# A change to a kernel

A Trainium2 kernel in Tile for eight cores. Each change is traced through the code before it is run; then its result is given, and at the end why.

## The inputs

From the reference program:

~~~python
D_MODEL = 1024
BATCH = 1
SEQ = 512
DEPTH = 2
N_A = DEPTH // 2
N_B = DEPTH - N_A
CONV_WIDTH = 3
N_HEADS = 8
HEAD_DIM = 64
V_DIM = 2 * HEAD_DIM
D_FF = 4 * D_MODEL
Q_BLOCK = 128
EPS = 1e-6
NEG_INF = -1e30
kernel_name = "yoco_shortconv_diffattn_trunk"
_drawn_inputs = setup_float32
def setup_float32(seed: int = 0) -> dict:
    key = jax.random.key(0)
    ks = jax.random.split(key, 24)
    f32 = jnp.float32
    def nrm(k, shape, scale):
        return jax.random.normal(k, shape, f32) * scale
    def gain(k, shape):
        return 1.0 + 0.02 * jax.random.normal(k, shape, f32)
    D = D_MODEL
    return {
        "x": jax.random.normal(ks[0], (BATCH, SEQ, D), f32),
        "a_norm": gain(ks[1], (N_A, D)),
        "a_w_in": nrm(ks[2], (N_A, D, 3 * D), D ** -0.5),
        "a_conv": nrm(ks[3], (N_A, CONV_WIDTH, D), CONV_WIDTH ** -0.5),
        "a_w_out": nrm(ks[4], (N_A, D, D), D ** -0.5),
        "kv_norm": gain(ks[5], (D,)),
        "w_kv": nrm(ks[6], (D, N_HEADS * 2 * HEAD_DIM + N_HEADS * V_DIM), D ** -0.5),
        "k_norm": gain(ks[7], (HEAD_DIM,)),
        "b_norm": gain(ks[8], (N_B, D)),
        "w_q": nrm(ks[9], (N_B, D, N_HEADS * 2 * HEAD_DIM), D ** -0.5),
        "q_norm": gain(ks[10], (N_B, HEAD_DIM)),
        "lam_q1": nrm(ks[11], (N_B, HEAD_DIM), 0.1),
        "lam_k1": nrm(ks[12], (N_B, HEAD_DIM), 0.1),
        "lam_q2": nrm(ks[13], (N_B, HEAD_DIM), 0.1),
        "lam_k2": nrm(ks[14], (N_B, HEAD_DIM), 0.1),
        "sub_norm": gain(ks[15], (N_B, V_DIM)),
        "w_o": nrm(ks[16], (N_B, N_HEADS * V_DIM, D), (N_HEADS * V_DIM) ** -0.5),
        "mlp_norm": gain(ks[17], (DEPTH, D)),
        "w_up": nrm(ks[18], (DEPTH, D, D_FF), D ** -0.5),
        "w_down": nrm(ks[19], (DEPTH, D_FF, D), D_FF ** -0.5),
    }
def setup_float32(seed=0):
    import zlib
    import numpy as np
    out = dict(_drawn_inputs(seed))
    spreads = {}
    factors = {'kv_norm': 6.849,
     'k_norm': 8.0,
     'b_norm': 8.0,
     'q_norm': 8.0,
     'lam_k1': 3.357,
     'lam_q2': 3.85,
     'lam_k2': 5.641,
     'sub_norm': 8.0,
     'mlp_norm': 2.83}
    for name, (base, spread) in spreads.items():
        noise = np.random.default_rng([zlib.crc32(name.encode()), seed]).standard_normal(out[name].shape)
        drawn = base * np.exp(spread * noise) if base else spread * noise
        out[name] = __import__('jax').numpy.asarray(drawn.astype(out[name].dtype))
    for name, factor in factors.items():
        out[name] = (out[name] * factor).astype(out[name].dtype)
    return out
def setup_inputs():
    return {k: jnp.asarray(v).astype(jnp.bfloat16) for k, v in setup_float32(0).items()}
~~~

## The kernel

This version passes the check below.

~~~python
import math
from concourse import mybir
import concourse.bass as bass
ALU = mybir.AluOpType
AF = mybir.ActivationFunctionType
AX = mybir.AxisListType
BF = mybir.dt.bfloat16
F32 = mybir.dt.float32
FP = mybir.dt.float16
CORES = ("core_a", "core_b", "hbm")
GROUPS = [list(range(8))]
EPS = 1e-6
LAM_INIT = 0.8 - 0.6 * math.exp(-0.3 * 1)
NEG = -1e30
Q = 4
T = 128
D = 1024
RSC = 2.0 ** -4
BIAS = 4.0
WINDOW = 0.12
BANKS = 8
def input_shard_spec():
    return {
        "a_w_out": (None, None, CORES),
        "w_q": (None, None, CORES),
        "w_o": (None, None, CORES),
        "w_up": (None, None, CORES),
        "w_down": (None, CORES, None),
    }
class Step:
    __slots__ = ("eng", "dur", "r", "w", "banks", "fn", "q", "lat", "lp", "start", "end", "pre", "idx")
class Plan:
    def __init__(self):
        self.steps = []
    def add(self, eng, dur, r, w, fn, q=0, banks=(), lat=0.1, pre=0.0):
        s = Step()
        s.eng, s.dur, s.r, s.w, s.banks, s.fn, s.q, s.lat, s.pre = eng, dur, list(r), list(w), list(banks), fn, q, lat, pre
        s.start = s.end = None
        s.idx = len(self.steps)
        self.steps.append(s)
    def order(self):
        steps = self.steps
        writer = {}
        for s in steps:
            for k in s.w:
                assert k not in writer, k
                writer[k] = s
        deps = [[writer[k] for k in s.r] for s in steps]
        users = [[] for _ in steps]
        for s in steps:
            for d in deps[s.idx]:
                users[d.idx].append(s)
        touch = {}
        for s in steps:
            for b in s.banks:
                touch.setdefault(b, []).append(s)
        def path(s):
            if s.lp is None:
                s.lp = s.pre + s.dur + s.lat + max([path(u) for u in users[s.idx]], default=0.0)
            return s.lp
        for s in steps:
            s.lp = None
        for s in reversed(steps):
            path(s)
        prio = [s.lp + BIAS * (Q - 1 - s.q) for s in steps]
        free = {}
        bank_free = [0.0] * BANKS
        bank_of = {}
        left = [len(d) for d in deps]
        ready = [s for s in steps if left[s.idx] == 0]
        est = [0.0] * len(steps)
        done = []
        INF = 1e9
        while ready:
            cand = []
            for s in ready:
                t = max(est[s.idx], free.get(s.eng, 0.0))
                new = [b for b in s.banks if b not in bank_of]
                if new:
                    t = max(t, min(bank_free))
                if t < INF:
                    cand.append((t, -prio[s.idx], s))
            assert cand, "no bank"
            t0, _, s0 = min(cand, key=lambda c: (c[0], c[1]))
            t, _, s = min((c for c in cand if c[2].eng == s0.eng and c[0] <= t0 + WINDOW), key=lambda c: (c[1], c[0]))
            ready.remove(s)
            for b in s.banks:
                if b not in bank_of:
                    i = min(range(BANKS), key=lambda j: (bank_free[j] > t, -bank_free[j] if bank_free[j] <= t else 0))
                    bank_of[b] = i
                    bank_free[i] = INF
            s.start, s.end = t, t + s.dur
            free[s.eng] = s.end
            done.append(s)
            for b in s.banks:
                if all(x.start is not None for x in touch[b]):
                    bank_free[bank_of[b]] = max(x.end + x.lat for x in touch[b])
            for u in users[s.idx]:
                est[u.idx] = max(est[u.idx], s.end + s.lat + u.pre)
                left[u.idx] -= 1
                if left[u.idx] == 0:
                    ready.append(u)
        assert len(done) == len(steps)
        self.span = max(s.end for s in steps)
        return sorted(steps, key=lambda s: (s.start, s.idx))
def kernel(tc, ins, outs):
    nc = tc.nc
    pid = nc.partition_id()
    V, S, PE, G, SP = nc.vector, nc.scalar, nc.tensor, nc.gpsimd, nc.sync
    own = bass.ds(pid * 128, 128)
    P = Plan()
    with tc.sbuf_pool(name="const", bufs=1) as cp, \
         tc.sbuf_pool(name="wts", bufs=1) as wp, \
         tc.sbuf_pool(name="act", bufs=1) as ap, \
         tc.psum_pool(name="ps", bufs=BANKS) as pp:
        def bank(dt=F32):
            return pp.tile([128, 512 if dt == F32 else 1024], dt, name="bank", tag="bank")
        def per_q(nm, shape, dt, tag=None):
            return [ap.tile(shape, dt, name=f"{nm}{q}", **({"tag": f"{tag}{q}"} if tag else {})) for q in range(Q)]
        def kp(src):
            return src.rearrange("(k p) f -> p k f", p=128)
        xr = per_q("xr", [128, D], BF, tag="xr")
        win = wp.tile([128, 8, 3, 128], BF, name="win", tag="win")
        wo_a = wp.tile([128, 8, 128], BF, name="wo_a")
        wo_b = wp.tile([128, 8, 128], BF, name="wo_b")
        wup = [wp.tile([128, 8, 512], BF, name=f"wup{l}") for l in range(2)]
        wdn = [wp.tile([128, 4, D], BF, name=f"wdn{l}") for l in range(2)]
        wqkvf = wp.tile([128, 8, 384], FP, name="wqkvf")
        rowsN = cp.tile([8, 128], BF, name="rowsN")
        rowsA = cp.tile([8, 128], BF, name="rowsA")
        rowsB = cp.tile([32, 128], BF, name="rowsB")
        lamr = cp.tile([1, 4, 64], BF, name="lamr")
        SYNC = mybir.DependencyInfo(mybir.DependencyClass.Sync, mybir.DependencyReason.DATA)
        gates = {}
        def dma(out, in_, gate=None, eng=None):
            i = (eng or SP).dma_start(out=out, in_=in_)
            if gate is not None:
                tc.add_manual_dep(i.ins, gates[gate].ins.name, SYNC, reason="load order")
        ident = cp.tile([128, 128], FP, name="ident")
        identb = cp.tile([128, 128], BF, name="identb")
        identf = cp.tile([128, 128], F32, name="identf")
        maskn = cp.tile([128, 128], BF, name="maskn")
        onesb = cp.tile([128, 1], BF, name="onesb")
        onesr = cp.tile([1, 128], F32, name="onesr")
        zeros = cp.tile([128, 512], BF, name="zeros")
        epst = cp.tile([128, 1], F32, name="epst")
        gainN = cp.tile([128, 8], F32, name="gainN")
        gainA = cp.tile([128, 8], F32, name="gainA")
        gainB = cp.tile([128, 32], F32, name="gainB")
        qg = cp.tile([128, 2], F32, name="qg")
        subg = cp.tile([128, 1], F32, name="subg")
        neglam = cp.tile([128, 1], F32, name="neglam")
        lp = cp.tile([1, 2, 64], F32, name="lp")
        l2 = cp.tile([1, 2], F32, name="l2")
        l3 = cp.tile([1, 1], F32, name="l3")
        G_A = {"mlp0": gainA[:, 0:1], "mlp1": gainA[:, 1:2], "c0": gainA[:, 2:3], "c1": gainA[:, 3:4], "c2": gainA[:, 4:5]}
        u = ap.tile([128, 2 + Q * T], F32, name="u")
        kT = ap.tile([128, Q * T], FP, name="kT")
        vt = ap.tile([128, Q, 128], FP, name="vt")
        junk = [ap.tile([128, D], BF, name=f"junk{i}") for i in range(2)]
        xn = per_q("xn", [128, D], FP, tag="xn")
        xnT = per_q("xnT", [128, 8, T], FP, tag="xnT")
        ms0, lnx, r0, ir0, eph = (per_q(n, [128, 1], F32) for n in ("ms0_", "lnx", "r0_", "ir0_", "eph"))
        R0 = per_q("R0_", [128, T], F32)
        x0T = per_q("x0T", [128, T], FP)
        xg = [per_q(f"xg{i}_", [128, T], F32) for i in range(2)]
        vs, y, bs = per_q("vs", [128, T], F32, tag="vs"), per_q("y", [128, T], F32, tag="y"), per_q("bs", [128, T], F32)
        gmine, gall = per_q("gmine", [128, T], FP), per_q("gall", [128, 8, T], FP)
        XDT = (FP, FP, BF)
        xm = [per_q(f"xm{i}_", [128, T], XDT[i]) for i in range(3)]
        xa = [per_q(f"xa{i}_", [128, 8, T], XDT[i]) for i in range(3)]
        sq_ = [per_q(f"sq{i}_", [128, T], BF) for i in range(3)]
        sm_ = [per_q(f"ssm{i}_", [128, 1], F32) for i in range(3)]
        sa = [per_q(f"ssa{i}_", [128, 8, 1], F32) for i in range(3)]
        msx = [per_q(f"msx{i}_", [128, 1], F32) for i in range(3)]
        res = [per_q("res0_", [128, T], F32), xm[1], per_q("res2_", [128, T], F32)]
        PDT = (FP, BF)
        pa = [per_q(f"pa{i}_", [128, 8, T], PDT[i]) for i in range(2)]
        omine, oall = per_q("omine", [128, T], FP), per_q("oall", [128, 8, T], FP)
        xo = per_q("xo", [128, T], FP)
        fm, fa = per_q("fm", [128, 128], BF), per_q("fa", [128, 8, 128], BF)
        shared = [t for grp in (gall, oall, fa, *xa, *sa, *pa) for t in grp]
        late = {}
        def new(key, shape, dt, tag=None):
            nm = "_".join(str(k) for k in key)
            late[key] = ap.tile(shape, dt, name=nm, **({"tag": tag} if tag else {}))
            return late[key]
        NX = 11 * Q
        with tc.collective(replica_groups=GROUPS, shared_outs=[t[:] for t in shared], sems=NX) as cc:
            sems = list(cc.sems)
            def exchange(dst, src, pat="R p f -> S p R f", a2a=False):
                s = sems.pop()
                n = cc.remote_dma_broadcast_einops(dst[:], src[:], remote_sem=s,
                                                   **({"rearrange": pat} if a2a else {"repeat": pat}))
                cc.wait_inc(s, n, acquire=[dst[:]])
            def pe(dur, r, w, fn, q, banks):
                P.add("PE", dur, r, w, fn, q, banks, lat=0.12)
            def act(dur, r, w, fn, q, banks=()):
                P.add("ACT", dur, r, w, fn, q, banks, lat=0.15)
            def dve(dur, r, w, fn, q, banks=()):
                P.add("DVE", dur, r, w, fn, q, banks, lat=0.1)
            def xch(r, w, fn, q, small=False):
                P.add("X", 0.03 if small else 0.75, r, w, fn, q, lat=0.3, pre=0.5)
            def ld(dur, r, w, fn, q=0):
                P.add("X", dur, r, w, fn, q, lat=1.1, pre=1.15)
            B = {}
            E = mybir.EngineType
            region = tc.manual_schedule(engines={E.PE, E.Activation, E.DVE, E.Pool})
            region.__enter__()
            V.memset(rowsA[:], 0.0)
            V.memset(rowsB[:], 0.0)
            V.memset(epst[:], EPS)
            S.dma_start(out=rowsN[:], in_=ins["a_norm"][0].rearrange("(k p) -> k p", p=128))
            for b in range(3):
                SP.dma_start(out=xr[b][:], in_=ins["x"][0, b * 128:(b + 1) * 128, :])
            for j in (1, 2, 0):
                SP.dma_start(out=win[:, :, j, :], in_=kp(ins["a_w_in"][0][:, bass.ds(pid * 128 + j * 1024, 128)]))
                if j == 1:
                    SP.dma_start(out=rowsA[0:2, :], in_=ins["mlp_norm"][:, own])
                    SP.dma_start(out=rowsA[2:5, :], in_=ins["a_conv"][0][:, own])
            SP.dma_start(out=xr[3][:], in_=ins["x"][0, 384:512, :])
            SP.dma_start(out=wo_a[:], in_=kp(ins["a_w_out"][0]))
            S.preload_act_table_set("natural_log_exp_and_others")
            V.memset(identf[:], 1.0)
            G.affine_select(out=identf[:], in_=identf[:], pattern=[[-1, 128]], compare_op=ALU.is_equal, fill=0.0,
                            base=0, channel_multiplier=1)
            V.memset(zeros[:], 0.0)
            V.memset(maskn[:], 0.0)
            V.memset(onesb[:], 1.0)
            V.memset(onesr[:], 1.0)
            V.memset(u[:, 0:2], 0.0)
            V.memset(qg[:], 0.0)
            V.tensor_copy(out=identb[:], in_=identf[:])
            V.tensor_copy(out=ident[:], in_=identf[:])
            G.affine_select(out=maskn[:], in_=maskn[:], pattern=[[-1, 128]], compare_op=ALU.is_ge, fill=NEG,
                            base=0, channel_multiplier=1)
            wb = bank()
            for _ in range(9):
                PE.matmul(wb[:], lhsT=zeros[:, 0:128], rhs=zeros[:], start=True, stop=True)
            for key, t in (("x0", 2.8), ("x1", 3.6), ("x2", 4.5), ("x3", 9.9), ("wc", 6.2), ("wv", 7.7), ("wb", 9.15),
                           ("rowsN", 3.0), ("rowsA", 6.5), ("woa", 11.4)):
                P.add("at_" + key, 0.0, [], [key], None, 0, lat=t)
            P.add("PE", 5.0, [], ["warm"], None, 0, lat=0.0)
            def rows_T(key, out, rows, n):
                def f():
                    B[key] = bank(BF)
                    PE.transpose(B[key][:, 0:n], rows[:], identb[0:n, 0:n])
                pe(0.07, [key, "warm"], [key + "t"], f, 0, [key])
                act(0.06, [key + "t"], [key + "g"], lambda: S.copy(out[:], B[key][:, 0:n]), 0, [key])
            rows_T("rowsN", gainN, rowsN, 8)
            rows_T("rowsA", gainA, rowsA, 8)
            def load(key, out, in_, dur, gate=None):
                ld(dur, [gate] if gate else ["woa_q"], [key], lambda: dma(out, in_, gate))
            P.add("at_woa_q", 0.0, [], ["woa_q"], None, 0, lat=9.1)
            UG = {0: [None, None, None, ("g", 0)], 1: [("pm", 0, 0, 1), ("pm", 0, 0, 1), ("pm", 0, 1, 1), ("pm", 0, 1, 1)]}
            DG = {0: [("g", 1), ("g", 1), ("g", 2), ("xm", 0, 0)], 1: [("xm", 1, 0), ("xm", 1, 1), ("xm", 1, 1), ("pm", 0, 3, 1)]}
            def load_up(l):
                s = kp(ins["w_up"][l])
                for c in range(4):
                    load(("up", l, c), wup[l][:, 2 * c:2 * c + 2, :], s[:, 2 * c:2 * c + 2, :], 0.78, UG[l][c])
            def load_dn(l):
                s = kp(ins["w_down"][l])
                for c in range(4):
                    load(("dn", l, c), wdn[l][:, c, :], s[:, c, :], 0.78, DG[l][c])
            load_up(0)
            load_dn(0)
            wq = {}
            def load_qkv():
                src = (ins["w_q"][0], ins["w_kv"][:, own], ins["w_kv"][:, bass.ds(pid * 128 + 1024, 128)])
                gs = (("xm", 0, 1), ("xm", 0, 2), ("xm", 0, 3))
                for c in range(2):
                    for j in range(3):
                        def f(c=c, j=j, g=gs[j]):
                            if not wq:
                                wq["t"] = wp.tile([128, 8, 384], BF, name="wqkv", tag="win")
                            dma(wq["t"][:, 4 * c:4 * c + 4, j * 128:(j + 1) * 128], kp(src[j])[:, 4 * c:4 * c + 4, :], g)
                        ld(0.75, [gs[j]], [("wq", c, j)], f, 0)
            load_qkv()
            load_up(1)
            load("wob", wo_b[:], kp(ins["w_o"][0]), 1.46, ("pm", 0, 2, 1))
            load_dn(1)
            def rows_late():
                SP.dma_start(out=rowsB[0:8, :], in_=ins["kv_norm"][:].rearrange("(k p) -> k p", p=128))
                SP.dma_start(out=rowsB[8:16, :], in_=ins["b_norm"][0].rearrange("(k p) -> k p", p=128))
                SP.dma_start(out=rowsB[16:17, :], in_=ins["sub_norm"][:, :])
                for c in range(2):
                    SP.dma_start(out=rowsB[17:18, c * 64:(c + 1) * 64], in_=ins["q_norm"][:, :])
                    SP.dma_start(out=rowsB[18:19, c * 64:(c + 1) * 64],
                                 in_=ins["k_norm"][:].rearrange("(o d) -> o d", o=1))
                for n, nm in enumerate(("lam_q1", "lam_k1", "lam_q2", "lam_k2")):
                    SP.dma_start(out=lamr[:, n, :], in_=ins[nm][:, :])
            P.add("X", 0.1, [("g", 1)], ["rowsB"], rows_late, 0, lat=6.0, pre=1.0)
            rows_T("rowsB", gainB, rowsB, 32)
            def small_consts():
                for c in range(2):
                    sl = slice(c * 64, (c + 1) * 64)
                    V.tensor_scalar(out=qg[sl, c:c + 1], in0=gainB[sl, 17:18], scalar1=gainB[sl, 18:19], scalar2=0.125,
                                    op0=ALU.mult, op1=ALU.mult)
                V.tensor_scalar(out=subg[:], in0=gainB[:, 16:17], scalar1=1.0 - LAM_INIT, scalar2=None, op0=ALU.mult)
                V.tensor_tensor(out=lp[:, 0, :], in0=lamr[:, 0, :], in1=lamr[:, 1, :], op=ALU.mult)
                V.tensor_tensor(out=lp[:, 1, :], in0=lamr[:, 2, :], in1=lamr[:, 3, :], op=ALU.mult)
                V.tensor_reduce(out=l2[:], in_=lp[:], axis=AX.X, op=ALU.add)
            def lam_mm():
                B["lam"] = bank()
                PE.matmul(B["lam"][:, 0:1], lhsT=onesr[:], rhs=l3[:], start=True, stop=True)
            dve(1.0, ["rowsBg"], ["qg", "l2"], small_consts, 1)
            act(0.1, ["l2"], ["l2e"], lambda: S.activation(l2[:], l2[:], AF.Exp), 1)
            dve(0.13, ["l2e"], ["l3"], lambda: V.tensor_scalar(
                out=l3[:], in0=l2[:, 1:2], scalar1=l2[:, 0:1], scalar2=-LAM_INIT, op0=ALU.subtract, op1=ALU.add), 1)
            pe(0.3, ["l3"], ["lamp"], lam_mm, 1, ["lam"])
            dve(0.1, ["lamp"], ["lam"], lambda: V.tensor_copy(out=neglam[:], in_=B["lam"][:, 0:1]), 1, ["lam"])
            for k in range(8):
                act(0.2, ["rowsBg", ("wq", k // 4, 0)], [("fq", k)], lambda k=k: S.activation(
                    wqkvf[:, k, 0:128], wq["t"][:, k, 0:128], AF.Copy, scale=gainB[:, 8 + k:9 + k]), 0)
                dve(0.2, ["rowsBg", ("wq", k // 4, 1), ("wq", k // 4, 2)], [("fk", k)], lambda k=k: V.tensor_scalar(
                    out=wqkvf[:, k, 128:384], in0=wq["t"][:, k, 128:384], scalar1=gainB[:, k:k + 1], scalar2=None,
                    op0=ALU.mult), 0)
            def front(q):
                xb = xr[q]
                def sq_act():
                    S.activation(junk[0][:], xb[:], AF.Square, scale=1.0 / 32, accum_out=ms0[q][:])
                def sq_dve():
                    V.scalar_tensor_tensor(out=junk[1][:], in0=xb[:], scalar=1.0 / D, in1=xb[:], op0=ALU.mult,
                                           op1=ALU.mult, accum_out=ms0[q][:])
                (dve if q == 1 else act)(1.1 if q == 1 else 1.04, [f"x{q}"], [("ms0", q)], sq_dve if q == 1 else sq_act, q)
                act(0.19, [("ms0", q)], [("lnx", q)], lambda: S.activation(lnx[q][:], ms0[q][:], AF.Ln, bias=epst[:]), q)
                act(0.1, [("lnx", q)], [("r0", q)], lambda: S.activation(r0[q][:], lnx[q][:], AF.Exp, scale=-0.5), q)
                dve(0.4, [("r0", q)], [("xn", q)], lambda: V.tensor_scalar(
                    out=xn[q][:], in0=xb[:], scalar1=r0[q][:], scalar2=None, op0=ALU.mult), q)
                def tr(j):
                    t = B["xt", q, j] = bank(FP)
                    for k in range(4):
                        kk = 4 * j + k
                        PE.transpose(t[:, k * T:(k + 1) * T], xn[q][:, kk * 128:(kk + 1) * 128], ident[:])
                def ev0():
                    V.tensor_tensor(out=xnT[q][:, 0:4, :], in0=B["xt", q, 0][:, 0:512].rearrange("p (k t) -> p k t", k=4),
                                    in1=gainN[:, 0:4].unsqueeze(2).to_broadcast([128, 4, T]), op=ALU.mult)
                def ev1():
                    for k in range(4):
                        S.activation(xnT[q][:, 4 + k, :], B["xt", q, 1][:, k * T:(k + 1) * T], AF.Copy,
                                     scale=gainN[:, 4 + k:5 + k])
                for j in range(2):
                    pe(0.27, [("xn", q), "warm"], [("xt", q, j)], lambda j=j: tr(j), q, [("xt", q, j)])
                dve(0.6, [("xt", q, 0), "rowsNg"], [("xnT", q, 0)], ev0, q, [("xt", q, 0)])
                act(1.0, [("xt", q, 1), "rowsNg"], [("xnT", q, 1)], ev1, q, [("xt", q, 1)])
                def r0_mm():
                    B["r0", q] = bank()
                    PE.matmul(B["r0", q][:, 0:T], lhsT=r0[q][:].to_broadcast([128, 128]), rhs=identf[:], start=True,
                              stop=True)
                pe(0.26, [("r0", q), "warm"], [("r0p", q)], r0_mm, q, [("r0", q)])
                act(0.16, [("r0p", q)], [("R0", q)], lambda: S.copy(R0[q][:], B["r0", q][:, 0:T]), q, [("r0", q)])
                def own_tr():
                    B["own", q] = bank(FP)
                    PE.transpose(B["own", q][:, 0:T], xn[q][:, own], ident[:])
                pe(0.07, [("xn", q)], [("own", q)], own_tr, q, [("own", q)])
                act(0.16, [("own", q)], [("x0T", q)], lambda: S.copy(x0T[q][:], B["own", q][:, 0:T]), q, [("own", q)])
                act(0.25, [("x0T", q), "rowsAg"], [("xg", 0, q)], lambda: S.activation(
                    xg[0][q][:], x0T[q][:], AF.Copy, scale=G_A["mlp0"]), q)
                act(0.1, [("lnx", q)], [("ir0", q)], lambda: S.activation(ir0[q][:], lnx[q][:], AF.Exp, scale=0.5), q)
                act(0.1, [("lnx", q)], [("eph0", q)], lambda: S.activation(eph[q][:], lnx[q][:], AF.Exp, scale=-1.0), q)
                dve(0.07, [("eph0", q)], [("eph", q)], lambda: V.tensor_scalar(
                    out=eph[q][:], in0=eph[q][:], scalar1=EPS, scalar2=None, op0=ALU.mult), q)
                def in_mm(j, slot):
                    if slot != 1:
                        B["in", q, slot // 2] = bank()
                    o = B["in", q, slot // 2][:, (slot % 2) * T:(slot % 2 + 1) * T]
                    for k in range(8):
                        PE.matmul(o, lhsT=win[:, k, j, :], rhs=xnT[q][:, k, :], start=k == 0, stop=k == 7)
                xs = [("xnT", q, 0), ("xnT", q, 1)]
                pe(0.54, xs + ["wc"], [("c", q)], lambda: in_mm(1, 0), q, [("in", q, 0)])
                pe(0.54, xs + ["wv", ("c", q)], [("v", q)], lambda: in_mm(2, 1), q, [("in", q, 0)])
                pe(0.54, xs + ["wb"], [("b", q)], lambda: in_mm(0, 2), q, [("in", q, 1)])
                cv = lambda: B["in", q, 0]
                o = 2 + q * T
                act(0.16, [("v", q)], [("vs", q)], lambda: S.copy(vs[q][:], cv()[:, T:2 * T]), q, [("in", q, 0)])
                dve(0.2, [("vs", q)], [("u", q)], lambda: V.tensor_tensor(
                    out=u[:, o:o + T], in0=cv()[:, 0:T], in1=vs[q][:], op=ALU.mult), q, [("in", q, 0)])
                prev = [("u", q - 1)] if q else []
                dve(0.2, [("u", q), "rowsAg"], [("y0", q)], lambda: V.tensor_scalar(
                    out=y[q][:], in0=u[:, o:o + T], scalar1=G_A["c2"], scalar2=None, op0=ALU.mult), q)
                dve(0.3, [("y0", q)] + prev, [("y1", q)], lambda: V.scalar_tensor_tensor(
                    out=y[q][:], in0=u[:, o - 1:o - 1 + T], scalar=G_A["c1"], in1=y[q][:], op0=ALU.mult, op1=ALU.add), q)
                dve(0.3, [("y1", q)], [("y2", q)], lambda: V.scalar_tensor_tensor(
                    out=y[q][:], in0=u[:, o - 2:o - 2 + T], scalar=G_A["c0"], in1=y[q][:], op0=ALU.mult, op1=ALU.add), q)
                dve(0.2, [("b", q), ("R0", q)], [("bs", q)], lambda: V.tensor_tensor(
                    out=bs[q][:], in0=B["in", q, 1][:, 0:T], in1=R0[q][:], op=ALU.mult), q, [("in", q, 1)])
                def g():
                    gates["g", q] = V.tensor_tensor(out=gmine[q][:], in0=bs[q][:], in1=y[q][:], op=ALU.mult)
                dve(0.2, [("bs", q), ("y2", q)], [("g", q)], g, q)
                xch([("g", q)], [("G", q)], lambda: exchange(gall[q], gmine[q]), q)
            def stats(i, q, dep):
                act(0.2, [dep], [("sq", i, q)], lambda: S.activation(sq_[i][q][:], res[i][q][:], AF.Square), q)
                def mm():
                    B["st", i, q] = bank()
                    PE.matmul(B["st", i, q][:, 0:1], lhsT=sq_[i][q][:], rhs=onesb[:], start=True, stop=True)
                pe(0.05, [("sq", i, q)], [("stp", i, q)], mm, q, [("st", i, q)])
                dve(0.07, [("stp", i, q)], [("sm", i, q)], lambda: V.tensor_copy(
                    out=sm_[i][q][:], in_=B["st", i, q][:, 0:1]), q, [("st", i, q)])
                xch([("sm", i, q)], [("S", i, q)], lambda: exchange(sa[i][q], sm_[i][q]), q, small=True)
            def mean_square(i, q):
                ms = msx[i][q]
                V.tensor_reduce(out=ms[:], in_=sa[i][q][:].rearrange("p r b -> p b r"), axis=AX.X, op=ALU.add)
                V.scalar_tensor_tensor(out=ms[:], in0=ms[:], scalar=1.0 / D, in1=eph[q][:], op0=ALU.mult, op1=ALU.add)
            def out_proj(i, q, w, wkey, src, skey, res_in, rkeys, rg, g):
                def mm():
                    B["op", i, q] = bank()
                    for k in range(8):
                        PE.matmul(B["op", i, q][:, 0:T], lhsT=w[:, k, :], rhs=src[q][:, k, :], start=k == 0, stop=k == 7)
                pe(0.54, [skey, wkey], [("opp", i, q)], mm, q, [("op", i, q)])
                def pay():
                    gates["xm", i, q] = V.scalar_tensor_tensor(
                        out=xm[i][q][:], in0=B["op", i, q][:, 0:T], scalar=g, in1=rg[q][:], op0=ALU.mult, op1=ALU.add)
                dve(0.28, [("opp", i, q)] + rkeys, [("xm", i, q)], pay, q, [("op", i, q)])
                xch([("xm", i, q)], [("X", i, q)], lambda: exchange(xa[i][q], xm[i][q]), q)
                dve(0.2, [("opp", i, q)] + rkeys, [("res", i, q)], lambda: V.tensor_tensor(
                    out=res[i][q][:], in0=B["op", i, q][:, 0:T], in1=res_in[:], op=ALU.add), q, [("op", i, q)])
                stats(i, q, ("res", i, q))
            def mlp(l, i, q):
                def up(j):
                    z = B["up", l, q, j] = bank()
                    for mm in range(2):
                        m = 2 * j + mm
                        for k in range(8):
                            PE.matmul(z[:, mm * T:(mm + 1) * T], lhsT=wup[l][:, k, m * 128:(m + 1) * 128],
                                      rhs=xa[i][q][:, k, :], start=k == 0, stop=k == 7)
                def relu(j):
                    if ("r", l, q) not in late:
                        new(("r", l, q), [128, 512], FP, tag=f"r{q}")
                    S.activation(late["r", l, q][:, 256 * j:256 * j + 256], B["up", l, q, j][:, 0:256], AF.Relu, scale=RSC)
                def square(j):
                    if ("a", l, q) not in late:
                        new(("a", l, q), [128, 512], PDT[l], tag=f"a{q}")
                    r = late["r", l, q][:, 256 * j:256 * j + 256]
                    V.tensor_tensor(out=late["a", l, q][:, 256 * j:256 * j + 256], in0=r, in1=r, op=ALU.mult)
                for j in range(2):
                    pe(1.06, [("X", i, q)] + [("up", l, c) for c in range(4)], [("up_", l, q, j)], lambda j=j: up(j), q,
                       [("up", l, q, j)])
                    act(0.27, [("up_", l, q, j)], [("r", l, q, j)], lambda j=j: relu(j), q, [("up", l, q, j)])
                    dve(0.2, [("r", l, q, j)], [("a", l, q, j)], lambda j=j: square(j), q)
                def down(j):
                    z = B["dn", l, q, j] = bank()
                    a = late["a", l, q]
                    for mm in range(4):
                        m = 4 * j + mm
                        for k in range(4):
                            PE.matmul(z[:, mm * T:(mm + 1) * T], lhsT=wdn[l][:, k, m * 128:(m + 1) * 128],
                                      rhs=a[:, k * T:(k + 1) * T], start=k == 0, stop=k == 3)
                def evac(j):
                    if ("pm", l, q) not in late:
                        new(("pm", l, q), [128, 8, T], PDT[l], tag=f"xnT{q}")
                    o = late["pm", l, q][:, 4 * j:4 * j + 4, :].rearrange("p m t -> p (m t)")
                    if j:
                        gates["pm", l, q, j] = S.copy(o, B["dn", l, q, j][:])
                    else:
                        gates["pm", l, q, j] = V.tensor_copy(out=o, in_=B["dn", l, q, j][:])
                for j in range(2):
                    pe(1.06, [("a", l, q, 0), ("a", l, q, 1)] + [("dn", l, c) for c in range(4)], [("dn_", l, q, j)],
                       lambda j=j: down(j), q, [("dn", l, q, j)])
                    (act if j else dve)(0.48 if j else 0.6, [("dn_", l, q, j)], [("pm", l, q, j)], lambda j=j: evac(j), q,
                                        [("dn", l, q, j)])
                xch([("pm", l, q, 0), ("pm", l, q, 1)], [("PA", l, q)],
                    lambda: exchange(pa[l][q], late["pm", l, q], "R p S f -> S p R f", a2a=True), q)
                def ms():
                    mean_square(i, q)
                    V.reciprocal(out=msx[i][q][:], in_=msx[i][q][:])
                def ms_mm():
                    B["ms", l, q] = bank()
                    PE.matmul(B["ms", l, q][:, 0:T], lhsT=msx[i][q][:].to_broadcast([128, 128]), rhs=identf[:], start=True,
                              stop=True)
                def r2():
                    t = new(("r2", l, q), [128, T], F32, tag=f"vs{q}")
                    V.scalar_tensor_tensor(out=t[:], in0=B["ms", l, q][:, 0:T], scalar=RSC ** -2, in1=R0[q][:],
                                           op0=ALU.mult, op1=ALU.mult)
                dve(0.6, [("S", i, q), ("eph", q)], [("ms", l, q)], ms, q)
                pe(0.27, [("ms", l, q)], [("msp", l, q)], ms_mm, q, [("ms", l, q)])
                dve(0.28, [("msp", l, q), ("R0", q)], [("r2", l, q)], r2, q, [("ms", l, q)])
                def sum_mm():
                    B["sum", l, q] = bank()
                    for r in range(8):
                        PE.matmul(B["sum", l, q][:, 0:T], lhsT=(ident if l == 0 else identb)[:], rhs=pa[l][q][:, r, :],
                                  start=r == 0, stop=r == 7)
                def scaled():
                    t = new(("t2", l, q), [128, T], F32, tag=f"y{q}")
                    V.tensor_tensor(out=t[:], in0=B["sum", l, q][:, 0:T], in1=late["r2", l, q][:], op=ALU.mult)
                pe(0.54, [("PA", l, q)], [("sum", l, q)], sum_mm, q, [("sum", l, q)])
                dve(0.2, [("sum", l, q), ("r2", l, q)], [("t2", l, q)], scaled, q, [("sum", l, q)])
            def mlp0_out(q):
                def add():
                    gates["xm", 1, q] = V.tensor_tensor(out=xm[1][q][:], in0=late["t2", 0, q][:], in1=res[0][q][:],
                                                        op=ALU.add)
                dve(0.2, [("t2", 0, q), ("res", 0, q)], [("xm", 1, q)], add, q)
                xch([("xm", 1, q)], [("X", 1, q)], lambda: exchange(xa[1][q], xm[1][q]), q)
                act(0.25, [("xm", 1, q), "rowsAg"], [("xg", 1, q)], lambda: S.activation(
                    xg[1][q][:], xm[1][q][:], AF.Copy, scale=G_A["mlp1"]), q)
                stats(1, q, ("xm", 1, q))
            def attention(q):
                n = (q + 1) * 128
                rx, ep, s4 = (ap.tile([128, c], F32, name=f"{nm}{q}") for nm, c in (("rx", 1), ("ep", 1), ("s4", 4)))
                sqk = ap.tile([128, 256], F32, name=f"sqk{q}")
                qr = ap.tile([128, 128], FP, name=f"qr{q}")
                kn = ap.tile([128, 2, 64], FP, name=f"kn{q}")
                qT = ap.tile([128, 2, 128], FP, name=f"qT{q}")
                mx, sx = (ap.tile([128, 2], F32, name=f"{nm}{q}") for nm in ("mx", "sx"))
                nl, e0, so = (ap.tile([128, 1], F32, name=f"{nm}{q}") for nm in ("nl", "e0_", "so"))
                on = ap.tile([128, 128], FP, name=f"on{q}")
                def scales():
                    mean_square(1, q)
                    V.tensor_scalar(out=ep[:], in0=msx[1][q][:], scalar1=EPS, scalar2=None, op0=ALU.mult)
                dve(0.55, [("S", 1, q), ("eph", q)], [("ep", q)], scales, q)
                act(0.1, [("ep", q)], [("rx0", q)], lambda: S.activation(rx[:], msx[1][q][:], AF.Ln), q)
                act(0.1, [("rx0", q)], [("rx", q)], lambda: S.activation(rx[:], rx[:], AF.Exp, scale=-0.5), q)
                def qkv():
                    B["z", q] = bank()
                    for k in range(8):
                        PE.matmul(B["z", q][:, 0:384], lhsT=xa[1][q][:, k, :], rhs=wqkvf[:, k, :], start=k == 0,
                                  stop=k == 7)
                pe(1.35, [("X", 1, q)] + [(f, k) for k in range(8) for f in ("fq", "fk")], [("z", q)], qkv, q, [("z", q)])
                z = lambda: B["z", q]
                act(0.27, [("z", q)], [("sqk", q)], lambda: S.activation(sqk[:], z()[:, 0:256], AF.Square, scale=0.125),
                    q, [("z", q)])
                dve(0.34, [("sqk", q)], [("s4a", q)], lambda: V.tensor_reduce(
                    out=s4[:], in_=sqk[:].rearrange("p (g d) -> p g d", g=4), axis=AX.X, op=ALU.add), q)
                act(0.16, [("z", q)], [("qr", q)], lambda: S.copy(qr[:], z()[:, 0:128]), q, [("z", q)])
                act(0.19, [("s4a", q), ("ep", q)], [("s4b", q)], lambda: S.activation(s4[:], s4[:], AF.Ln, bias=ep[:]), q)
                act(0.1, [("s4b", q)], [("s4", q)], lambda: S.activation(s4[:], s4[:], AF.Exp, scale=-0.5), q)
                dve(0.2, [("s4", q), ("z", q)], [("kn", q)], lambda: V.tensor_tensor(
                    out=kn[:], in0=z()[:, 128:256].rearrange("p (g d) -> p g d", g=2),
                    in1=s4[:, 2:4].unsqueeze(2).to_broadcast([128, 2, 64]), op=ALU.mult), q, [("z", q)])
                act(0.25, [("z", q), ("rx", q)], [("vt", q)], lambda: S.activation(
                    vt[:, q, :], z()[:, 256:384], AF.Copy, scale=rx[:]), q, [("z", q)])
                def tq():
                    B["tq", q] = bank(FP)
                    PE.transpose(B["tq", q][:, 0:128], qr[:], ident[:])
                def tk():
                    B["tk", q] = bank(FP)
                    PE.transpose(B["tk", q][:, 0:128], kn[:].rearrange("p g d -> p (g d)"), ident[:])
                pe(0.07, [("qr", q)], [("tq", q)], tq, q, [("tq", q)])
                for c in range(2):
                    dve(0.19, [("tq", q), "qg"], [("qT", q, c)], lambda c=c: V.tensor_scalar(
                        out=qT[:, c, :], in0=B["tq", q][:, 0:128], scalar1=qg[:, c:c + 1], scalar2=None, op0=ALU.mult),
                        q, [("tq", q)])
                pe(0.07, [("kn", q)], [("tk", q)], tk, q, [("tk", q)])
                dve(0.13, [("tk", q)], [("kT", q)], lambda: V.tensor_copy(
                    out=kT[:, q * 128:n], in_=B["tk", q][:, 0:128]), q, [("tk", q)])
                def score(c):
                    zz = B["sc", q, c] = bank()
                    PE.matmul(zz[:, 0:n], lhsT=qT[:, c, :], rhs=kT[:, 0:n], start=True, stop=False)
                    PE.matmul(zz[:, q * 128:n], lhsT=identb[:], rhs=maskn[:], start=False, stop=True)
                def expo(c):
                    if ("p", q) not in late:
                        new(("p", q), [128, 2, 512], FP, tag=f"xn{q}")
                    S.activation(late["p", q][:, c, 0:n], B["sc", q, c][:, 0:n], AF.Exp, bias=mx[:, c:c + 1],
                                 scale=s4[:, c:c + 1], accum_out=sx[:, c:c + 1])
                ks = [("kT", j) for j in range(q + 1)]
                for c in range(2):
                    pe(0.066 * (q + 2), [("qT", q, c)] + ks, [("sc", q, c)], lambda c=c: score(c), q, [("sc", q, c)])
                    dve(0.07 + 0.134 * (q + 1), [("sc", q, c)], [("mx", q, c)], lambda c=c: V.tensor_reduce(
                        out=mx[:, c:c + 1], in_=B["sc", q, c][:, 0:n], axis=AX.X, op=ALU.max, negate=True), q,
                        [("sc", q, c)])
                    dve(0.07, [("mx", q, c), ("s4", q)], [("mb", q, c)], lambda c=c: V.tensor_tensor(
                        out=mx[:, c:c + 1], in0=mx[:, c:c + 1], in1=s4[:, c:c + 1], op=ALU.mult), q)
                    act(0.33 + 0.107 * (q + 1), [("mb", q, c)], [("p", q, c)], lambda c=c: expo(c), q, [("sc", q, c)])
                dve(0.08, [("p", q, 1)], [("nl0", q)], lambda: V.reciprocal(out=nl[:], in_=sx[:, 1:2]), q)
                dve(0.19, [("nl0", q), ("p", q, 0), "lam"], [("nl", q)], lambda: V.tensor_scalar(
                    out=nl[:], in0=nl[:], scalar1=sx[:, 0:1], scalar2=neglam[:], op0=ALU.mult, op1=ALU.mult), q)
                def mix():
                    t = new(("aa", q), [128, 2, 512], FP, tag=f"xr{q}")
                    p = late["p", q]
                    V.scalar_tensor_tensor(out=t[:, 0, 0:n], in0=p[:, 1, 0:n], scalar=nl[:], in1=p[:, 0, 0:n],
                                           op0=ALU.mult, op1=ALU.add)
                dve(0.13 + 0.134 * (q + 1), [("nl", q)], [("aa", q)], mix, q)
                dve(0.13, [("p", q, 0)], [("e0", q)], lambda: V.tensor_scalar(
                    out=e0[:], in0=sx[:, 0:1], scalar1=sx[:, 0:1], scalar2=EPS, op0=ALU.mult, op1=ALU.mult), q)
                def at():
                    B["at", q] = bank(FP)
                    for j in range(q + 1):
                        PE.transpose(B["at", q][:, j * 128:(j + 1) * 128], late["aa", q][:, 0, j * 128:(j + 1) * 128],
                                     ident[:])
                def at_ev():
                    (S.copy if q % 2 else V.tensor_copy)(late["aa", q][:, 1, 0:n], B["at", q][:, 0:n])
                pe(0.07 * (q + 1), [("aa", q)], [("at", q)], at, q, [("at", q)])
                if q % 2:
                    act(0.05 + 0.107 * (q + 1), [("at", q)], [("aT", q)], at_ev, q, [("at", q)])
                else:
                    dve(0.065 + 0.067 * (q + 1), [("at", q)], [("aT", q)], at_ev, q, [("at", q)])
                def pv():
                    B["o", q] = bank()
                    for j in range(q + 1):
                        PE.matmul(B["o", q][:, 0:128], lhsT=late["aa", q][:, 1, j * 128:(j + 1) * 128], rhs=vt[:, j, :],
                                  start=j == 0, stop=j == q)
                pe(0.07 * (q + 1), [("aT", q)] + [("vt", j) for j in range(q + 1)], [("o", q)], pv, q, [("o", q)])
                act(0.25, [("o", q)], [("so0", q)], lambda: S.activation(
                    junk[0][:, 0:128], B["o", q][:, 0:128], AF.Square, scale=128 ** -0.5, accum_out=so[:]), q, [("o", q)])
                act(0.19, [("so0", q), ("e0", q)], [("so1", q)], lambda: S.activation(so[:], so[:], AF.Ln, bias=e0[:]), q)
                act(0.1, [("so1", q)], [("so", q)], lambda: S.activation(so[:], so[:], AF.Exp, scale=-0.5), q)
                dve(0.32, [("so", q), ("r0", q)], [("on", q)], lambda: V.tensor_scalar(
                    out=on[:], in0=B["o", q][:, 0:128], scalar1=so[:], scalar2=r0[q][:], op0=ALU.mult, op1=ALU.mult), q,
                    [("o", q)])
                def ot():
                    B["ot", q] = bank(FP)
                    PE.transpose(B["ot", q][:, 0:128], on[:], ident[:])
                pe(0.07, [("on", q)], [("ot", q)], ot, q, [("ot", q)])
                act(0.25, [("ot", q), "qg"], [("om", q)], lambda: S.activation(
                    omine[q][:], B["ot", q][:, 0:128], AF.Copy, scale=subg[:]), q, [("ot", q)])
                xch([("om", q)], [("O", q)], lambda: exchange(oall[q], omine[q]), q)
            def finish(q):
                dve(0.2, [("t2", 1, q), ("res", 2, q)], [("xo", q)], lambda: V.tensor_tensor(
                    out=xo[q][:], in0=late["t2", 1, q][:], in1=res[2][q][:], op=ALU.add), q)
                def tr():
                    B["ft", q] = bank(FP)
                    PE.transpose(B["ft", q][:, 0:T], xo[q][:], ident[:])
                pe(0.07, [("xo", q)], [("ft", q)], tr, q, [("ft", q)])
                act(0.25, [("ft", q), ("ir0", q)], [("fm", q)], lambda: S.activation(
                    fm[q][:], B["ft", q][:, 0:T], AF.Copy, scale=ir0[q][:]), q, [("ft", q)])
                xch([("fm", q)], [("F", q)], lambda: exchange(fa[q], fm[q]), q)
                P.add("SP", 0.1, [("F", q)], [("out", q)], lambda: SP.dma_start(
                    out=outs[0][0, q * T:(q + 1) * T, :], in_=fa[q][:].rearrange("p r f -> p (r f)")), q, lat=3.5)
            for q in range(Q):
                front(q)
                out_proj(0, q, wo_a, "woa", gall, ("G", q), x0T[q], [("xg", 0, q)], xg[0], G_A["mlp0"])
                mlp(0, 0, q)
                mlp0_out(q)
                attention(q)
                out_proj(2, q, wo_b, "wob", oall, ("O", q), res[1][q], [("xg", 1, q)], xg[1], G_A["mlp1"])
                mlp(1, 2, q)
                finish(q)
            for s in P.order():
                if s.fn is not None:
                    s.fn()
            region.__exit__(None, None, None)
~~~

## The check

Each version is built for the chip and then run in the instruction-level simulator with its race detector on. The run must end, and the outputs must be finite and agree with the reference within bounds. A version can fail by a data race, a semaphore race, a deadlock, NaN or inf, wrong values, a read of memory that it has not written, or a refusal by the build. The simulator fills memory that was never written with NaN and refuses most reads of bytes that still belong to an earlier tile. Tile gives a tile its slot at its first write; tiles of one tag take their slots in the order in which the code first writes them, while other ready work may be reordered; a deadlock over slots is found when the kernel is built.

## Change 1, to the kernel above

~~~diff
--- before.py
+++ after.py
@@ -120,11 +120,12 @@
         def kp(src):
             return src.rearrange("(k p) f -> p k f", p=128)
         xr = per_q("xr", [128, D], BF, tag="xr")
-        win = wp.tile([128, 8, 3, 128], BF, name="win", tag="win")
+        win = wp.tile([128, 8, 3, 128], BF, name="win")
         wo_a = wp.tile([128, 8, 128], BF, name="wo_a")
         wo_b = wp.tile([128, 8, 128], BF, name="wo_b")
         wup = [wp.tile([128, 8, 512], BF, name=f"wup{l}") for l in range(2)]
         wdn = [wp.tile([128, 4, D], BF, name=f"wdn{l}") for l in range(2)]
+        wqkv = wp.tile([128, 8, 384], BF, name="wqkv")
         wqkvf = wp.tile([128, 8, 384], FP, name="wqkvf")
         rowsN = cp.tile([8, 128], BF, name="rowsN")
         rowsA = cp.tile([8, 128], BF, name="rowsA")
@@ -205,7 +206,7 @@
                 P.add("X", dur, r, w, fn, q, lat=1.1, pre=1.15)
             B = {}
             E = mybir.EngineType
-            region = tc.manual_schedule(engines={E.PE, E.Activation, E.DVE, E.Pool})
+            region = tc.manual_schedule(engines={E.PE, E.Activation, E.DVE, E.Pool, E.SP})
             region.__enter__()
             V.memset(rowsA[:], 0.0)
             V.memset(rowsB[:], 0.0)
@@ -264,15 +265,13 @@
                     load(("dn", l, c), wdn[l][:, c, :], s[:, c, :], 0.78, DG[l][c])
             load_up(0)
             load_dn(0)
-            wq = {}
+            wq = {"t": wqkv}
             def load_qkv():
                 src = (ins["w_q"][0], ins["w_kv"][:, own], ins["w_kv"][:, bass.ds(pid * 128 + 1024, 128)])
                 gs = (("xm", 0, 1), ("xm", 0, 2), ("xm", 0, 3))
                 for c in range(2):
                     for j in range(3):
                         def f(c=c, j=j, g=gs[j]):
-                            if not wq:
-                                wq["t"] = wp.tile([128, 8, 384], BF, name="wqkv", tag="win")
                             dma(wq["t"][:, 4 * c:4 * c + 4, j * 128:(j + 1) * 128], kp(src[j])[:, 4 * c:4 * c + 4, :], g)
                         ld(0.75, [gs[j]], [("wq", c, j)], f, 0)
             load_qkv()
~~~

### Trace

1. The hunks, in order.
 - `win` loses `tag="win"`, and a tile `wqkv` [128, 8, 384] BF is created in pool `wts`. This touches SBUF space and the old shared tag.
 - `E.SP` joins the engines of `tc.manual_schedule`, so SP's loads and stores follow the emitted order.
 - `wq = {"t": wqkv}` replaces the empty dict.
 - The lazy `wp.tile(..., tag="win")` inside `f` is removed.

2. Space. `wqkv` costs 8·384·2 = 6144 bytes per partition.
 - `wts`: win 6144, wo_a and wo_b 4096, wup 16384, wdn 16384, wqkvf 6144, wqkv 6144, in all 55296.
 - `const`, with small tiles padded to 32 bytes: about 5024.
 - `act`, first part: xr 8192, u 2080, kT and vt 2048, junk 4096, xn 8192, xnT 8192, five scalar sets 640, R0 2048, x0T 1024, xg 4096, vs/y/bs 6144. Running total 46752.
 - gmine and gall 9216, xm 3072, xa 24576, sq 3072, sm/sa/msx 1152, res 4096, pa 16384, omine and oall 9216, xo 1024, fm and fa 9216. Running total 127776.
 - Late r and a tiles 8192, and attention 4·2560 = 10240. Total 146208. `p`, `aa`, `pm`, `r2` and `t2` reuse tags.
 - The sum is 206528. The Trainium skill's SBUF page gives about 208 KiB usable. That leaves about 6,300 bytes, so it fits on the printed tiles.

3. Are all of `wqkv`'s bytes written before they are read? For c=0, j=0..2, the DMA fills k 0..3 and columns 0..127, 128..255, 256..383. For c=1 it fills k 4..7 of the same columns. The first readers are `fq` k=0, with `("wq", 0, 0)`, and `fk` k=0, with `("wq", 0, 1)` and `("wq", 0, 2)`. k=4 reads on c=1, and so does k=7. Each reader is emitted after its writers, and the tile accesses give Tile the true dependency. `wq["t"][:, k, 128:384]` now names the one tile `wqkv`, so the name resolves on every path.

4. Does removing the shared tag lose an ordering that something needed? The old order kept the `wqkv` load behind the last `in_mm` reading `win[:, k, j, :]`. The two tiles now have separate bytes, so that order protects nothing. The gates `("xm", 0, 1..3)` remain as load order only. `win` without an explicit tag still has its own default tag, and no other tile is named `win`.

5. Can SP, now in order, wait for something queued behind itself? Issue order comes from `sorted(steps, key=lambda s: (s.start, s.idx))`. A user's earliest start is `s.end + s.lat + u.pre`, never before its producer starts. All printed latencies are positive except `warm`, which lasts 5.0. The emission is therefore topological.
 - First trips: the prologue DMAs for x blocks 0..2, win j=1, the rowsA rows, win j=2 and 0, x block 3 and wo_a. Of these, only the rowsA loads have an earlier write to wait for, `V.memset(rowsA[:], 0.0)`, emitted before them.
 - Middle: a `wqkv` chunk waits for `gates["xm", 0, 1]`. `pay` stores that entry and is the step writing key `("xm", 0, 1)`, so it is emitted first and needs only earlier SP loads such as wo_a.
 - Last: the output store q=3 reads `fa[3]`, after `("F", 3)`, whose exchange is emitted before it.

6. Could a slot wait turn this order into a cycle? With the old shared tag, a `wqkv` load gated by q=1 could sit on SP ahead of work needed to finish q=3's reads of `win`. With its own slot it no longer waits for the readers of `win`. Remaining reused tags (`xr`, `xn`, `xnT`, `vs`, `y`, `r`, `a`) get their later tiles first written by ACT or DVE, not by an SP load. So no SP load itself waits for a slot.

7. Do the cores hold each other up? A store waits for all eight cores' `fm`. Every core emits the same plan; `pid` only changes slices. Each core's send precedes its own `cc.wait_inc`, so an ordered SP still lets each send be reached. A topological common order serves whichever engine carries the remote DMA.

8. Gates themselves: `UG[1]` uses `("pm", 0, 0, 1)` and `("pm", 0, 1, 1)`, set by `evac(1)`; `DG[0]` uses `("g", 1)`, `("g", 2)` and `("xm", 0, 0)`. Each is also the load's `r` key, so no lookup comes before its assignment. DMA completion does not rest on SP order: the Trainium skill's DMA page says one queue does not order completions. The consumers' tile dependencies supply the waits.

9. No fault is met. The riskiest new access is the gated load on the ordered SP queue, closed by the plan's topological emission together with the private `wqkv` tile. Residual risk lies in space taken by unseen collective code. The forecast is a pass.

Verdict before the run: it passes the check (chance of passing: 84 in 100).

### Result

The version passed the check.

## Why change 1 passed

A near version deadlocked:

~~~text
concourse.bass_interp.DeadlockException: Deadlock detected!
Tile wqkv_707 (needed by I-708, InstDMACopy from kernel.py::136) is waiting for a slot of tag 'win' of pool 'wts' (bufs=1); all of that tag's slots are held by win_117.
If the tiles on a line above must be live at the same time, raise bufs= for their tag or give some of them another tag.
Core 0, ins I-746, InstDMACopy from kernel.py::136 deadlocked waiting for instruction I-708, InstDMACopy from kernel.py::136 to start in instruction I-746
Core 0, ins I-774, InstDMACopy from kernel.py::136 deadlocked waiting for instruction I-746, InstDMACopy from kernel.py::136 to start in instruction I-774
[cut]
~~~

From that version to this one:

~~~diff
--- before.py
+++ after.py
@@ -121,9 +121,10 @@
             return src.rearrange("(k p) f -> p k f", p=128)
         xr = per_q("xr", [128, D], BF, tag="xr")
-        win = wp.tile([128, 8, 3, 128], BF, name="win", tag="win")
+        win = wp.tile([128, 8, 3, 128], BF, name="win")
         wo_a = wp.tile([128, 8, 128], BF, name="wo_a")
         wo_b = wp.tile([128, 8, 128], BF, name="wo_b")
         wup = [wp.tile([128, 8, 512], BF, name=f"wup{l}") for l in range(2)]
         wdn = [wp.tile([128, 4, D], BF, name=f"wdn{l}") for l in range(2)]
+        wqkv = wp.tile([128, 8, 384], BF, name="wqkv")
         wqkvf = wp.tile([128, 8, 384], FP, name="wqkvf")
         rowsN = cp.tile([8, 128], BF, name="rowsN")
@@ -265,5 +266,5 @@
             load_up(0)
             load_dn(0)
-            wq = {}
+            wq = {"t": wqkv}
             def load_qkv():
                 src = (ins["w_q"][0], ins["w_kv"][:, own], ins["w_kv"][:, bass.ds(pid * 128 + 1024, 128)])
@@ -272,6 +273,4 @@
                     for j in range(3):
                         def f(c=c, j=j, g=gs[j]):
-                            if not wq:
-                                wq["t"] = wp.tile([128, 8, 384], BF, name="wqkv", tag="win")
                             dma(wq["t"][:, 4 * c:4 * c + 4, j * 128:(j + 1) * 128], kp(src[j])[:, 4 * c:4 * c + 4, :], g)
                         ld(0.75, [gs[j]], [("wq", c, j)], f, 0)
~~~

The place most likely to break is SP's new fixed order, from `E.SP` in `manual_schedule`, meeting a slot wait. `order()` emits by `(s.start, s.idx)`, and each user starts no earlier than its producer's `s.end + s.lat + u.pre`, so declared keys cannot cycle. A tag's slot wait is not a declared key.

Here `wqkv = wp.tile([128, 8, 384], BF, name="wqkv")` has its own slot, and `win` shares none, so a `wqkv` load waits for its gate and its turn on SP, but for no reader of `win`.

The near version still had `tag="win"` on both tiles. Its message says wqkv_707, needed by I-708, waits for the one slot held by win_117, and that I-746 and I-774 wait in turn. The slot frees only after the last `in_mm` read of `win`. Likely, work that must run before that read needs I-708 or a load queued behind it; which load that is stands in the part of the chain that is cut.

In the first kernel SP was outside the set, so other ready loads could be reordered around the blocked one. That a slot is given at first write comes from the check's text; that `win` still held it comes from the message. That build error yields no program.

The trace in hindsight. The forecast was right. Step 6 decided it: the private slot removes the slot wait on SP that the plan does not list, and the near version's message bears that out. Step 6 has one incomplete statement: "Remaining reused tags (`xr`, `xn`, `xnT`, `vs`, `y`, `r`, `a`) get their later tiles first written by ACT or DVE". The tag `bank` is reused too, and PE writes it first; none is first written by an SP load, so it still holds that no SP load itself waits for a slot.

The space sums recount: 55296, 5024 and 146208 make 206528, about 6,300 under the limit of about 208 KiB. Step 7 left open which engine carries the remote DMA, and argued for either. The pass settles that doubt and the space doubt for the build and simulator; a chip was not run.

To carry over. When an engine that issues loads is put under a fixed order, check each tile it writes first for a shared tag, and whether the earlier tile's last reader can need a load queued behind it.
